# A change to a kernel

A Trainium2 kernel in raw Bass. Each change is traced through the code before it is run; then its result is given, and at the end why.

## The inputs

From the reference program:

~~~python
D_MODEL = 1024
BATCH = 1
SEQ = 1024
DEPTH = 2
GRID_W = 64
CTX_LEN = 256
F32 = jnp.float32
ALPHA = (2.0 * DEPTH) ** 0.25
BETA = (8.0 * DEPTH) ** -0.25
LN_EPS = 1e-5
NORM_EPS = 1e-6
NEG = -1e30
GLA_HEADS = 4
GLA_DK = 64
GLA_DV = 128
GLA_RANK = 16
GLA_TAU = 16.0
GLA_CHUNK = 64
NA_HEADS = 8
NA_DH = 64
NA_KH = 8
NA_KW = 16
ML_HEADS = 4
ML_DQK = 64
ML_DV = 128
ML_CHUNK = 64
SW_HEADS = 8
SW_KV_HEADS = 2
SW_DH = 64
SW_WINDOW = 128
SW_BLOCK = 128
ROPE_BASE = 10000.0
GLA_W = GLA_HEADS * GLA_DV
NA_W = NA_HEADS * NA_DH
ML_W = ML_HEADS * ML_DV
SW_W = SW_HEADS * SW_DH
EVEN_SPLITS = (GLA_HEADS * GLA_DK, GLA_HEADS * GLA_DK, GLA_W, GLA_W, 2 * GLA_RANK, NA_W, NA_W, NA_W, NA_W)
ODD_SPLITS = (ML_HEADS * ML_DQK, ML_HEADS * ML_DQK, ML_W, ML_W, 4 * ML_HEADS, SW_W, SW_KV_HEADS * SW_DH, SW_KV_HEADS * SW_DH, SW_W)
EVEN_IN = sum(EVEN_SPLITS)
ODD_IN = sum(ODD_SPLITS)
EVEN_OUT = GLA_W + NA_W
ODD_OUT = ML_W + SW_W
N_EVEN = (DEPTH + 1) // 2
N_ODD = DEPTH // 2
def setup_inputs(seed: int = 0) -> dict:
    key = jax.random.key(seed)
    ks = jax.random.split(key, 20)
    def nrm(k, shape, scale):
        return jax.random.normal(k, shape, F32) * scale
    ml_base = jnp.stack([jnp.full((ML_HEADS,), -1.0, F32), jnp.linspace(3.0, 6.0, ML_HEADS, dtype=F32)])
    return {
        'x': nrm(ks[0], (BATCH, SEQ, D_MODEL), 1.0),
        'c': nrm(ks[1], (BATCH, D_MODEL), 1.0),
        'ctx': nrm(ks[2], (BATCH, CTX_LEN, D_MODEL), 1.0),
        'c_ctx': nrm(ks[3], (D_MODEL,), 1.0),
        'w_ada': nrm(ks[4], (DEPTH, D_MODEL, 3 * D_MODEL), 0.5 * D_MODEL ** -0.5),
        'b_ada': nrm(ks[5], (DEPTH, 3 * D_MODEL), 0.02),
        'ln_g': 1.0 + nrm(ks[6], (DEPTH, D_MODEL), 0.02),
        'ln_b': nrm(ks[7], (DEPTH, D_MODEL), 0.02),
        'w_in_even': nrm(ks[8], (N_EVEN, D_MODEL, EVEN_IN), D_MODEL ** -0.5),
        'w_out_even': nrm(ks[9], (N_EVEN, EVEN_OUT, D_MODEL), BETA * EVEN_OUT ** -0.5),
        'gla_gate_w': nrm(ks[10], (N_EVEN, 2, GLA_RANK, GLA_HEADS * GLA_DK), GLA_RANK ** -0.5),
        'gla_gate_b': 2.0 + nrm(ks[11], (N_EVEN, 2, GLA_HEADS * GLA_DK), 0.1),
        'gla_norm_g': 1.0 + nrm(ks[12], (N_EVEN, GLA_W), 0.02),
        'na_rpb': nrm(ks[13], (N_EVEN, NA_HEADS, 2 * NA_KH - 1, 2 * NA_KW - 1), 0.1),
        'w_in_odd': nrm(ks[14], (N_ODD, D_MODEL, ODD_IN), D_MODEL ** -0.5),
        'w_out_odd': nrm(ks[15], (N_ODD, ODD_OUT, D_MODEL), BETA * ODD_OUT ** -0.5),
        'ml_gate_b': ml_base[None, None] + nrm(ks[16], (N_ODD, 2, 2, ML_HEADS), 0.1),
        'ml_norm_g': 1.0 + nrm(ks[17], (N_ODD, ML_W), 0.02),
        'sw_sink': nrm(ks[18], (N_ODD, SW_HEADS), 0.5),
    }
def setup_inputs(seed=0):
    import zlib
    import numpy as np
    out = dict(_drawn_inputs(seed))
    spreads = {}
    factors = {'ctx': 3.936,
     'c_ctx': 3.433,
     'b_ada': 6.716,
     'gla_gate_w': 4.282,
     'gla_gate_b': 8.0,
     'gla_norm_g': 38.57,
     'na_rpb': 64.0,
     'ml_norm_g': 60.042,
     'sw_sink': 64.0}
    for name, (base, spread) in spreads.items():
        noise = np.random.default_rng([zlib.crc32(name.encode()), seed]).standard_normal(out[name].shape)
        drawn = base * np.exp(spread * noise) if base else spread * noise
        out[name] = jnp.asarray(drawn.astype(out[name].dtype))
    for name, factor in factors.items():
        out[name] = (out[name] * factor).astype(out[name].dtype)
    return out
~~~

## The kernel

This version passes the check below. Parts that the changes do not touch are left out, as marked.

~~~python
from collections import namedtuple
from contextlib import ExitStack
import numpy as np
import concourse.bass as bass
from concourse import mybir
ALU = mybir.AluOpType
ACT = mybir.ActivationFunctionType
AX_X = mybir.AxisListType.X
F32 = mybir.dt.float32
P = 128
D = 1024
KT = D // P
LAT = 1024
CTX = 256
T = CTX + LAT
NT = T // P
CT = CTX // P
# ... lines 18 to 22 left out
CHUNK = 64
GRID_W = 64
ROWS = LAT // GRID_W
DH = 64
QSCALE = DH ** -0.5
NEG = -1e30
# ... lines 29 to 42 left out
BIAS = _off
VW = 129
VG = 8 * 3 + CT
GATE_ROWS = 64
WBUFS = 5
# ... lines 48 to 50 left out
FAST = (((0, 256), (512, 256)), ((CTX, 192), (CTX + 384, 192)))
NORMS = ([(0, 512), (512, 512), (LAST, 256)], [(0, 0), (CTX, 384), (CTX + 384, 384), (LAST, 256)])
# ... lines 53 to 59 stand in the diff
SEL_AT = 2 * LAT
GATES_AT = SEL_AT + 12 * P
GATES_SUM_AT = GATES_AT + 32 * KT
TABLES_W = GATES_SUM_AT + P
COLS = {}
# ... lines 65 to 91 left out
        lo, hi = max(t - 1, 2), min(t + 2, NT)
        nk, ctx_first = (hi - lo) * P, t == NT - 1
        bias = 0 if ctx_first else CTX + (lo - (t - 1)) * P
# ... lines 95 to 102 left out
GATE_ORDER = [0, 1, 2, 9, 3, 8, 4, 7, 5, 6]
# ... lines 104 to 107 left out
class Slot:
    pass
def interleave(main, filler):
    out, done, other = [], 0, 0
# ... lines 112 to 137 left out
    slots, passed, done, out = sum(not marked or s[0] == "gap" for s in main), 0, 0, []
# ... lines 139 to 166 left out
def paced(l, ci, head, centre, square, scale, following=0.8):
# ... lines 168 to 175 left out
        bank, stage = Slot(), Slot()
# ... lines 177 to 187 left out
def attention(l, fills, others):
# ... lines 189 to 208 left out
    out, at = [], 0
    for j in range(4):
        last = j == 3
        to = len(steps) if last else (j + 1) * per
        weave = interleave if l else alternate
        out += weave([s for step in steps[at:to] for s in step], fills[j])
        at = to
        if not last:
            to = (j + 1) * per + 3
# ... lines 218 to 220 left out
def scans(l, fills):
# ... lines 222 to 228 left out
    out, main = [], []
    for x in range(2 * NT + 3):
        if x in (NT, NT + 3):
            out += interleave(main, fills[x > NT])
# ... lines 233 to 238 stand in the diff
            main += [("lin_chunk", two, 0), ("lin_inside", two)]
        if one:
# ... lines 241 to 268 left out
        first, middle, second, third = (Slot() for _ in range(4))
# ... lines 270 to 299 left out
    out, at, used = [], 0, 0
    for n, e in enumerate(ends):
        out += products[at:e]
        at = e
# ... lines 304 to 307 left out
ROW_PARTS = ((0, CTX + 512), (CTX + 512, T))
# ... lines 309 to 345 left out
    last = attention(1, [rq[1], rq[2], rq[3], gates[7]], gates[4:7])
# ... lines 347 to 349 left out
        at = last.index(("top", ("att", 1, j, i), unit_of(("att", 1, j, i)), 1)) + 1
# ... lines 351 to 373 left out
        at = {"mm": 5, "rope": 5, "ada": 3, "ada_turn": 3, "lin_turn": 2, "rows_turn": 2, "vgather": 3, "gates": 3, "gates_sum": 3, "fast": 5}.get(st[0])
# ... lines 375 to 389 left out
BANK_OF, FORMER, BANK_TURN, BEFORE_ATT = {}, {}, {0: -1, 1: -2}, {}
# ... lines 391 to 399 left out
WEIGHT_AT = {k: n for n, k in enumerate(PLAN)}
# ... lines 401 to 420 left out
def before(uid, n=1):
# ... lines 422 to 433 left out
TURN_FORMER = turn_banks()
def turned_by(uid, hh):
    return max(g for g, group in enumerate(turn_groups(unit_of(uid))) for item in group if item and item[0] == hh)
class Counts:
    def __init__(self, known, sems):
        self.known, self.sems, self.now, self.new = known, sems, {}, {}
    def up(self, name, *keys, by=1):
        self.now[name] = self.now.get(name, 0) + by
        for key in keys:
# ... lines 443 to 445 left out
    def at(self, key):
        name, value = self.known[key] if self.known is not None else ("vector_done", 1)
        return self.sems[name], value
    def last(self, name):
        return self.sems[name], self.now[name]
# ... lines 451 to 454 left out
def build(nc, a, known):
    with ExitStack() as stack:
        def sb(name, shape):
            return stack.enter_context(nc.sbuf_tensor(name, shape, F32))
        def bank(name, n=1):
# ... lines 460 to 462 left out
        at, up = c.at, c.up
# ... lines 464 to 470 left out
        tables = sb("tables", [P, max(TABLES_W, 2 * BIAS)])
# ... lines 472 to 474 left out
        work = sb("work", [P, 4100 + 2 * T + P + 512])
        gate_w = sb("gate_w", [P, 512])
# ... lines 477 to 483 stand in the diff
        mixed = bank("mixed", 3)
        SCB = mixed[:, 512:1536]
        turned = bank("turned", 2)
        TP = [turned[:, 0:512], turned[:, 512:1024]]
        OV = mixed[:, 0:512]
        AV = TP[1][:, 0:P]
        MI = mixed[:, 512:1024]
        PJ = [bank("proj0"), mixed[:, 1024:1536], SC[:, 0:512], SC[:, 512:1024], MI, OV]
        def const(name):
            o, n = CONST[name]
            return consts[:, o:o + n]
# ... lines 495 to 497 left out
        ident = const("ident")
        def pq(slot):
            return pair[:, slot, 0:T]
        def pk(slot):
            return pair[:, slot, T:2 * T]
        def pv(slot):
            return pair[:, slot, 2 * T:2 * T + NT * 2 * VW].rearrange("p (t h w) -> p t h w", t=NT, h=2)
# ... lines 505 to 510 left out
        def lin_slot(l, p):
            return pair_slot(("ml" if l else "gla", p))[0]
# ... lines 513 to 555 left out
        def wait_bank(pe, u):
            former = FORMER[u]
            if former is None:
                return
            if isinstance(former, tuple):
                pe.wait_ge(*at(("softmax_dve", ("att", former[1], 3, N_UNITS[former[1]] - 1))))
            else:
# ... lines 563 to 575 stand in the diff
            o = t * 512 + d * 256 + p * P
# ... lines 577 to 584 stand in the diff
        def outs_of(l):
            vw = VW if l else P
            return SC[:, :].rearrange("p (h n) -> p h n", h=2)[:, :, 0:2 * vw].rearrange("p h (x w) -> p h x w", x=2)
        def both_tiles(ap, q):
# ... lines 589 to 596 stand in the diff
        osum = [work[:, 26 * P + 2 * VW:26 * P + 2 * VW + 512], work[:, 6788:7300]]
        x_stage = [work[:, o:o + 512] for o in (0, 512, 5120, 5632)]
# ... lines 599 to 601 left out
        def two(ap):
            return ap.rearrange("p (h n) -> p h n", h=2)
        def y_tiles(q):
            lo, hi = q["t"]
# ... lines 606 to 665 left out
        def step_before(q, first=0, by=1):
            n = q["p"] * (NT - first) + q["i"] - first - by
            return None if n < 0 else (q["l"], n // (NT - first), n % (NT - first) + first)
# ... lines 669 to 779 left out
        def _(pe):
            def done(ins, *keys):
                ins.then_inc(*up("tensor_done", *keys))
# ... lines 783 to 927 left out
                done(nc.tensor.matmul(PJ[BANK_OF[u]][:, 0:n], const("perm"), vstage[:, stage % 2, 0:n], start=True,
                                      stop=True), ("proj", u))
# ... lines 930 to 970 left out
            def s_ptrans(uid, unit, g):
                former = TURN_FORMER[(uid, g)]
                if former:
                    pe.wait_ge(*at(("pt", *former)))
# ... lines 975 to 1004 left out
            def s_gate0(t):
                if t == 0:
                    pe.wait_ge(*at(("filled_lr",)))
                    pe.wait_ge(*at(("loaded", "consts")))
                    for w in ("q", "k"):
                        pe.wait_ge(*at(("filled", "gla", 0, w)))
                x = GATE_ORDER.index(t)
                if x >= 2:
                    pe.wait_ge(*at(("g", GATE_ORDER[x - 2])))
                done(nc.tensor.matmul(SC[:, x % 2 * 512:x % 2 * 512 + 512], kvT[0:97, t * P:(t + 1) * P], gate_w[0:97, :],
                                      start=True, stop=True), ("gate", t))
            def s_lin_scale(q):
                l, p, i = q["l"], q["p"], q["i"]
# ... lines 1018 to 1077 stand in the diff
                done(last, ("attend", l, p, i))
            def s_lin_inside(q):
# ... lines 1080 to 1082 left out
                pe.wait_ge(*at(("attend_done", l, p, i)))
                pe.wait_ge(*at(("lin_o", l, p, i, 0)))
                for h in range(2):
                    for x, t in enumerate(q["t"]):
                        o = (2 * h + x) * CHUNK
# ... lines 1088 to 1105 stand in the diff
                if q["wanted"]:
                    if n:
                        pe.wait_ge(*at(("inside", l, p, i)))
                    elif step_before(q, first_wanted(l)):
                        pe.wait_ge(*at(("lin_read", *step_before(q, first_wanted(l)))))
                    for x, d in enumerate(q["d"]):
                        half = n if d == 0 else 1 - n
                        o = x * P + half * CHUNK
                        for h in range(2):
                            r = slice(h * DH, (h + 1) * DH)
# ... lines 1116 to 1122 stand in the diff
                    half = n if d == 0 else 1 - n
                    r = slice(half * CHUNK, (half + 1) * CHUNK)
                    for h in range(2):
                        o = x * P + h * DH
                        last = nc.tensor.matmul(TP[half][h * DH:(h + 1) * DH, P:P + vw], buf(q, "kd")[r, o:o + DH],
                                                pv(slot)[r, t, h, 0:vw], start=True, stop=True)
                done(last, ("update", l, p, i, n))
            def s_lin_turn(q, u):
# ... lines 1131 to 1137 left out
            def s_rows_turn(t, u):
# ... lines 1139 to 1142 left out
                for n, (x, k) in enumerate((x, k) for x in (t, t + 1) for k in (0, 6, 7)):
                    last = nc.tensor.transpose(PJ[BANK_OF[u]][:, n * GATE_ROWS:(n + 1) * GATE_ROWS],
                                               yT[0:GATE_ROWS, k, x * P:(x + 1) * P],
                                               ident[0:GATE_ROWS, 0:GATE_ROWS])
                done(last, ("proj", u))
# ... lines 1148 to 1154 stand in the diff
                if s[0] in part:
                    part[s[0]](*s[1:])
        @block.vector
        def _(dve):
            V = nc.vector
            def link(ins, *keys):
                ins.then_inc(*up("vector_done", *keys))
                dve.wait_ge(*c.last("vector_done"))
# ... lines 1163 to 1332 left out
            def s_top(uid, unit, hh):
# ... lines 1334 to 1337 left out
                if before(uid, 3):
                    dve.wait_ge(*at(("turned", before(uid, 3), turned_by(before(uid, 3), hh))))
                if l == 0 and i == 0:
                    dve.wait_ge(*at(("bias", j, hh)))
# ... lines 1342 to 1353 left out
            def s_ptrans(uid, unit, g):
                _, l, j, i = uid
                if g % 2:
                    dve.wait_ge(*at(("turned", uid, g)))
                    if before(uid, 2):
                        dve.wait_ge(*at(("pv", before(uid, 2))))
                    n = len(turn_groups(unit)[g]) * P
                    link(V.tensor_copy(prob_t[i % 2][:, 512 * g:512 * g + n], TP[1][:, 0:n]), ("pt", uid, g))
            def s_pv(uid, unit):
                _, l, j, i = uid
                dve.wait_ge(*at(("pv", uid)))
# ... lines 1365 to 1372 left out
            def s_gate0(t):
# ... lines 1374 to 1379 left out
                    link(V.memset(state[d], 0.0), *([("state0", l, p)] if d else []))
            def s_lin_scale(q):
# ... lines 1382 to 1398 stand in the diff
                if l == 0:
                    link(V.tensor_tensor(tiles(kd), ks, tiles(ekd), ALU.mult))
# ... lines 1401 to 1409 left out
                link(V.tensor_tensor(two(buf(q, "qin")), both_tiles(pq(slot), q), two(decays(q)), ALU.mult),
                     ("scale_done", l, p, i))
            def s_lin_attend(q):
                if not q["wanted"]:
                    return
                l, p, i = q["l"], q["p"], q["i"]
# ... lines 1416 to 1429 stand in the diff
                    o = x * P + half * CHUNK + (CHUNK - 1 if d == 0 else 0)
                    link(V.scalar_tensor_tensor(out=state[d][:, 0:vw], in0=state[d][:, 0:vw],
                                                scalar=decays(q)[:, o:o + 1], in1=TP[half][:, P:P + vw],
                                                op0=ALU.mult, op1=ALU.add), ("state", l, p, i, n, d))
            def s_lin_out(q):
# ... lines 1435 to 1441 stand in the diff
                if q["second"] and sum_before(q):
# ... lines 1443 to 1470 left out
            def s_lin_norm(q):
                l, p, i = q["l"], q["p"], q["i"]
                dve.wait_ge(*at(("rms", l, p, i)))
                scale = rstat[:, 4:8].unsqueeze(2).broadcast_to([P, 4, P])
                link(V.tensor_tensor(tiles(osum[i % 2]), tiles(osum[i % 2]), scale, ALU.mult), ("lin_y", l, p, i))
            def s_rows(part):
                lo, hi = ROW_PARTS[part]
                dve.wait_ge(*at(("gates_filled", hi)))
                for ci in norms_of(lo, hi - lo):
                    dve.wait_ge(*at(("spill", ci)))
                if part == 0:
                    dve.wait_ge(*at(("att_pe", 0, 3)))
# ... lines 1483 to 1499 stand in the diff
                                          R[3][f, lo - 1:lo] if part else 0.0, ALU.add, ALU.max))
                first, then = slice(CTX - 1, None, -1), slice(T - 1, CTX - 1, -1)
                if part == 0:
# ... lines 1503 to 1522 stand in the diff
                if f == 0:
# ... lines 1524 to 1547 left out
            def s_blend():
                scale, shift = mods[:, 1, 8:16, :], mods[:, 1, 0:8, :]
# ... lines 1550 to 1553 left out
            def s_next(ci, f):
# ... lines 1555 to 1557 left out
                link(V.tensor_scalar(y, y, col("ln_g", f), col("ln_b", f), ALU.mult, ALU.add), ("x_after", 0, ci, f))
# ... lines 1559 to 1565 stand in the diff
                if s[0] in part:
                    part[s[0]](*s[1:])
        @block.scalar
        def _(act):
            def link(ins, *keys):
                ins.then_inc(*up("scalar_done", *keys))
                act.wait_ge(*c.last("scalar_done"))
            def run(out, in_, func, keys=(), **kw):
                link(nc.scalar.activation(out, in_, func, **kw), *keys)
# ... lines 1575 to 1602 left out
            def s_mm(kind, dest, t0, n, u, stage, part):
# ... lines 1604 to 1647 left out
                elif dest == "kk":
                    act.wait_ge(*at(("lin_pe", False, 1)))
# ... lines 1650 to 1683 left out
            def s_ptrans(uid, unit, g):
                if g % 2:
                    return
                act.wait_ge(*at(("turned", uid, g)))
# ... lines 1688 to 1691 left out
            def s_gate0(t):
                act.wait_ge(*at(("gate", t)))
                x = GATE_ORDER.index(t)
                if x >= 2:
                    act.wait_ge(*at(("g", GATE_ORDER[x - 2])))
# ... lines 1697 to 1700 left out
            def s_lin_scale(q):
                l, p, i = q["l"], q["p"], q["i"]
                act.wait_ge(*at(("scale", l, p, i)))
                former = step_before(q, 0, 3)
# ... lines 1705 to 1730 stand in the diff
                l, p, i = q["l"], q["p"], q["i"]
                act.wait_ge(*at(("proj", u)))
                for h in range(2):
                    f = 2 * p + h
                    keys = []
                    if h:
                        keys = [("proj_free", u)]
# ... lines 1738 to 1740 left out
            def s_rows(part):
                lo, hi = ROW_PARTS[part]
# ... lines 1743 to 1771 left out
            def s_scale(l, ci, f):
                t0, n = NORMS[l][ci]
                act.wait_ge(*at(("scaled", l, ci, f)))
                if l == 0:
                    parts = [(1, 0, CTX), (0, CTX, n)] if t0 == 0 else [(0, t0, t0 + n)]
                    for w, lo, hi in parts:
                        run(hT[:, f, lo:hi], yT[:, f, lo:hi], ACT.Identity,
                            ([("h1_made", ci, f)] + ([("h1", ci)] if f == KT - 1 else [])) if w == 0 else [],
                            scale=blend[:, 0, f, w:w + 1], bias=blend[:, 1, f, w:w + 1])
                    return
# ... lines 1782 to 1788 stand in the diff
                if s[0] in part:
                    part[s[0]](*s[1:])
        @block.gpsimd
        def _(pool):
            def s_ptrans(uid, unit, g):
                if uid[1] and g == len(turn_groups(unit)) - 1:
# ... lines 1795 to 1800 left out
                    pool.tensor_tensor(sums, sums, unit_tokens(yT[:, 4 + j, :], unit), ALU.mult).then_inc(
                        *up("pool_done", ("sums_gated", uid)))
            def s_recip(uid, unit):
                pool.wait_ge(*at(("recip", uid)))
                if before(uid, 2):
                    two_back = before(uid, 2)
                    pool.wait_ge(*at(("turned", two_back, len(turn_groups(unit_of(two_back))) - 1)))
# ... lines 1808 to 1815 left out
def constants():
# ... lines 1817 to 1819 left out
    near, far = s % CHUNK <= t[:, 0:CHUNK], s % CHUNK >= t[:, 0:CHUNK]
    parts = {
        "ident": np.eye(P), "ones": np.ones((P, P)),
# ... lines 1823 to 1829 stand in the diff
    perm = np.zeros((P, P))
# ... lines 1831 to 1851 left out
        where = (pos // GRID_W if r % DH < DH // 2 else pos % GRID_W).astype(np.float32)
# ... lines 1853 to 1870 left out
        for to, fr in starts:
# ... lines 1872 to 1900 left out
    return np.stack([columns(k).reshape(KT, P, P).transpose(1, 0, 2) for k in PLAN + FIRST]), np.ascontiguousarray(lr)
# ... lines 1902 to 1912 left out
        lo = o + (CTX if r else 0)
# ... lines 1914 to 1959 left out
~~~

## The check

Each version is built for the chip and then run in the instruction-level simulator with its race detector on. The run must end, and the outputs must be finite and agree with the reference within bounds. A version can fail by a data race, a semaphore race, a deadlock, NaN or inf, wrong values, a read of memory that it has not written, or a refusal by the build. The simulator fills memory that was never written with NaN and refuses most reads of bytes that still belong to an earlier tile.

## Change 1, to the kernel above

~~~diff
--- before.py
+++ after.py
@@ -53,7 +53,7 @@
 CONST = {}
 _off = 0
 for _name, _w in (("ident", P), ("tri_f", P), ("tri_b", P), ("stri_f", P), ("stri_b", P), ("ones", P),
-                  ("mask", 3 * CHUNK), ("add", 3 * CHUNK), ("perm", P), ("band", 3 * P + 2 * CTX)):
+                  ("mask", 3 * CHUNK), ("add", 3 * P), ("perm", P), ("band", 3 * P + 2 * CTX)):
     CONST[_name] = (_off, _w)
     _off += _w
 CONST_W = _off
@@ -233,6 +233,14 @@
             main = []
         now, one, two, three = (steps[x - y] if 0 <= x - y < 2 * NT else None for y in range(4))
         turned = three and three["second"] and three["wanted"]
+        if l:
+            main += [("lin_norm", three)] * bool(turned) + ([("ml_update", two), ("ml_past", two)] if two else [])
+            main += [("ml_scale", now)] * bool(now) + [("ml_attend", one)] * bool(one)
+            main += [("ml_keys", now), ("ml_mask", now)] if now else []
+            main += [("ml_inside", two)] * bool(two) + [("lin_turn", three, Slot())] * bool(turned)
+            main += [("lin_out", two)] * bool(two) + [("lin_square", two)] * bool(two and two["second"] and two["wanted"])
+            main += [("lin_mul", now)] * bool(now) + [("gap",)]
+            continue
         if turned:
             main.append(("lin_square", three))
         if two:
@@ -477,7 +485,7 @@
         tokc = sb("tokc", [P, NT, 3, 8])
         rows2 = work[0:GATE_ROWS, 4100:4100 + 2 * T].rearrange("p (a b) -> p a b", a=2)
         blend = sb("blend", [P, 2, KT, 2])
-        rowm = sb("rowm", [GATE_ROWS, T // CHUNK])
+        rowm = sb("rowm", [GATE_ROWS, NT])
         stat = sb("stat", [P, 4, 8])
         rstat = sb("rstat", [P, 16])
         SC = bank("scores", 2)
@@ -563,13 +571,17 @@
                 pe.wait_ge(*at(("proj_free", former)))
         def lin(at, n=2):
             return work[:, at * P:(at + n) * P]
-        enb, ekd, kin, squares = lin(6), lin(8), lin(10), lin(24, 1)
+        enb, ekd, kin = lin(6), lin(8), lin(10)
+        def squares(l):
+            return work[:, 6660:6788] if l else lin(24, 1)
         def decays(q):
             return lin(2 * ((q["p"] * NT + q["i"]) % 3))
-        def weigh(q):
-            return lin(6 + 2 * (q["i"] % 2))
+        weigh = lin(6, 4)
         def buf(q, name):
-            return lin({"kd": 12, "qin": 16, "at": 20}[name] + 2 * (q["i"] % 2))
+            odd = q["i"] % 2
+            if q["l"]:
+                return lin(18 + 4 * odd, 4) if name == "at" else lin({"kd": 10, "qin": 14}[name] + 2 * odd)
+            return lin({"kd": 12, "qin": 16, "at": 20}[name] + 2 * odd)
         gates_of = yT[:, 4:8, :].rearrange("p k t -> p (k t)")
         gate_temp = [work[:, 4100:4612], work[:, 4612:5124]]
         def log_gates(t, d, p):
@@ -577,8 +589,10 @@
             return gates_of[:, o:o + P]
         def of_two(c):
             return mixed[:, 0:1024].rearrange("p (b n) -> p b n", b=2)[:, :, c * P:(c + 1) * P]
+        def attended():
+            return mixed[:, 0:1024].rearrange("p (b n) -> p b n", b=2)[:, :, 2 * P:4 * P]
         def keys_turned(l):
-            return of_two(3) if l else tiles(OV[:, 0:2 * P])
+            return tiles((MI if l else OV)[:, 0:2 * P])
         def out_of(l, h, x):
             vw = VW if l else P
             return SC[:, h * 512 + x * vw:h * 512 + (x + 1) * vw]
@@ -589,8 +603,9 @@
             lo, hi = q["t"]
             return ap.rearrange("p (t n) -> p t n", n=P)[:, lo:hi + 1:hi - lo, :]
         def by_heads(q, name):
-            o = CHUNK * q["d"][0]
-            return const(name)[:, o:o + 2 * CHUNK].unsqueeze(1).broadcast_to([P, 2, 2 * CHUNK])
+            w = P if q["l"] else CHUNK
+            o = w * q["d"][0]
+            return const(name)[:, o:o + 2 * w].unsqueeze(1).broadcast_to([P, 2, 2 * w])
         def tiles(ap):
             return ap.rearrange("p (x n) -> p x n", n=P)
         state = [work[:, 26 * P + d * VW:26 * P + (d + 1) * VW] for d in range(2)]
@@ -1018,60 +1033,116 @@
                 if i == 0:
                     for w in ("q", "k", "v0"):
                         pe.wait_ge(*at(("filled", "ml" if l else "gla", p, w)))
-                    if l:
-                        pe.wait_ge(*at(("rows_turned", NT - 2)))
-                        pe.wait_ge(*at(("tables",)))
-                if l == 0 and p == 0:
+                if p == 0:
                     for t in q["t"]:
                         pe.wait_ge(*at(("g", t)))
                 if step_before(q):
                     pe.wait_ge(*at(("scale_act", *step_before(q))))
                     pe.wait_ge(*at(("scale_done", *step_before(q))))
-                former = step_before(q)
-                if former and (not l or former[2] >= CT):
-                    pe.wait_ge(*at(("attend_done", *former)))
-                def turn_keys(x, to):
-                    t = q["t"][x]
-                    return nc.tensor.transpose(to, pk(lin_slot(l, p))[:, t * P:(t + 1) * P], ident)
-                if l:
-                    if q["wanted"]:
-                        for h in range(2):
-                            for x, (d, t) in enumerate(zip(q["d"], q["t"])):
-                                o = SEL_AT + (4 + d * 4 + 2 * p + h) * P
-                                for half in range(2):
-                                    r = slice(half * CHUNK, (half + 1) * CHUNK)
-                                    nc.tensor.matmul(OV[r, (2 * h + x) * CHUNK:(2 * h + x + 1) * CHUNK],
-                                                     tables[0:GATE_ROWS, o:o + CHUNK],
-                                                     rows2[:, 0, t * P + half * CHUNK:t * P + (half + 1) * CHUNK],
-                                                     start=True, stop=True)
-                    done(turn_keys(0, OV[:, 384:512]), ("spread", p, i))
-                    for x, (d, t) in enumerate(zip(q["d"], q["t"])):
-                        o = SEL_AT + (2 * d + p) * P
-                        nc.tensor.matmul(MI[:, x * P:(x + 1) * P], tables[0:GATE_ROWS, o:o + P],
-                                         rows2[:, 1, t * P:(t + 1) * P], start=True, stop=True)
-                    done(turn_keys(1, MI[:, 384:512]), ("scale", l, p, i))
-                    return
+                    pe.wait_ge(*at(("attend_done", *step_before(q))))
                 for x, (d, t) in enumerate(zip(q["d"], q["t"])):
                     g = log_gates(t, d, p)
                     nc.tensor.matmul(MI[:, x * P:(x + 1) * P], g, const("tri_" + "fb"[d]), start=True, stop=True)
                     nc.tensor.matmul((OV, MI)[x][:, 384:512], const("stri_" + "fb"[d]), g, start=True, stop=True)
-                for x in range(2):
-                    last = turn_keys(x, OV[:, x * P:(x + 1) * P])
+                for x, t in enumerate(q["t"]):
+                    last = nc.tensor.transpose(OV[:, x * P:(x + 1) * P], pk(lin_slot(l, p))[:, t * P:(t + 1) * P], ident)
                 done(last, ("scale", l, p, i))
+            def s_ml_scale(q):
+                p, i = q["p"], q["i"]
+                if i == 0:
+                    for w in ("q", "k", "v0"):
+                        pe.wait_ge(*at(("filled", "ml", p, w)))
+                    pe.wait_ge(*at(("rows_turned", NT - 2)))
+                    pe.wait_ge(*at(("tables",)))
+                if step_before(q):
+                    pe.wait_ge(*at(("scale_act", *step_before(q))))
+                    pe.wait_ge(*at(("scale_done", *step_before(q))))
+                two_back = step_before(q, 0, 2)
+                if two_back and two_back[2] >= CT:
+                    pe.wait_ge(*at(("attend_done", *two_back)))
+                if q["wanted"]:
+                    for h in range(2):
+                        for x, (d, t) in enumerate(zip(q["d"], q["t"])):
+                            o = SEL_AT + (4 + d * 4 + 2 * p + h) * P
+                            last = nc.tensor.matmul(TP[0][:, (2 * h + x) * P:(2 * h + x + 1) * P], tables[0:GATE_ROWS, o:o + P],
+                                                    rows2[:, 0, t * P:(t + 1) * P], start=True, stop=True)
+                    done(last, ("spread", p, i))
+                for x, (d, t) in enumerate(zip(q["d"], q["t"])):
+                    o = SEL_AT + (2 * d + p) * P
+                    nc.tensor.matmul(OV[:, x * P:(x + 1) * P], tables[0:GATE_ROWS, o:o + P],
+                                     rows2[:, 1, t * P:(t + 1) * P], start=True, stop=True)
+            def s_ml_keys(q):
+                p, i = q["p"], q["i"]
+                for x, t in enumerate(q["t"]):
+                    last = nc.tensor.transpose(keys_turned(1)[:, x, :], pk(lin_slot(1, p))[:, t * P:(t + 1) * P], ident)
+                done(last, ("scale", 1, p, i))
+            def s_ml_past(q):
+                p, i = q["p"], q["i"]
+                if not q["wanted"]:
+                    return
+                pe.wait_ge(*at(("scale_done", 1, p, i)))
+                for d in range(2):
+                    pe.wait_ge(*at(("state", 1, p, i - 1, 1, d)))
+                if step_before(q, CT):
+                    pe.wait_ge(*at(("lin_read", *step_before(q, CT))))
+                for x, d in enumerate(q["d"]):
+                    for h in range(2):
+                        r = slice(h * DH, (h + 1) * DH)
+                        last = nc.tensor.matmul(out_of(1, h, x), buf(q, "qin")[r, x * P:(x + 1) * P], state[d][r, 0:VW],
+                                                start=(x == 0), stop=False, skip_group_check=True)
+                done(last, ("lin_o", 1, p, i, 1))
+            def s_ml_attend(q):
+                p, i = q["p"], q["i"]
+                if not q["wanted"]:
+                    return
+                pe.wait_ge(*at(("scale_done", 1, p, i)))
+                if step_before(q, CT):
+                    pe.wait_ge(*at(("attend_done", *step_before(q, CT))))
+                for x, t in enumerate(q["t"]):
+                    for h in range(2):
+                        r = slice(h * DH, (h + 1) * DH)
+                        keys, queries = (ap(lin_slot(1, p))[r, t * P:(t + 1) * P] for ap in (pk, pq))
+                        last = nc.tensor.matmul((OV, MI)[h][:, 2 * P + x * P:2 * P + (x + 1) * P], keys, queries,
+                                                start=True, stop=True)
+                done(last, ("attend", 1, p, i))
+            def s_ml_update(q):
+                p, i = q["p"], q["i"]
+                if i == NT - 1:
+                    return
+                pe.wait_ge(*at(("scale_done", 1, p, i)))
+                if i == 0:
+                    pe.wait_ge(*at(("state0", 1, p)))
+                for d in range(2) if i else ():
+                    pe.wait_ge(*at(("state", 1, p, i - 1, 1, d)))
+                for x, t in enumerate(q["t"]):
+                    for h in range(2):
+                        o = x * P + h * DH
+                        last = nc.tensor.matmul(TP[1][h * DH:(h + 1) * DH, x * VW:(x + 1) * VW], buf(q, "kd")[:, o:o + DH],
+                                                pv(lin_slot(1, p))[:, t, h, 0:VW], start=True, stop=True)
+                done(last, ("update", 1, p, i, 1))
+            def s_ml_inside(q):
+                p, i = q["p"], q["i"]
+                if not q["wanted"]:
+                    return
+                pe.wait_ge(*at(("attend_done", 1, p, i)))
+                pe.wait_ge(*at(("lin_o", 1, p, i, 1)))
+                for h in range(2):
+                    for x, t in enumerate(q["t"]):
+                        o = (2 * h + x) * P
+                        last = nc.tensor.matmul(out_of(1, h, x), buf(q, "at")[:, o:o + P], pv(lin_slot(1, p))[:, t, h, 0:VW],
+                                                start=False, stop=True, skip_group_check=True)
+                done(last, ("inside", 1, p, i), *([("lin_pe", True, p)] if i == NT - 1 else []))
             def s_lin_attend(q):
                 if not q["wanted"]:
                     return
                 l, p, i = q["l"], q["p"], q["i"]
                 pe.wait_ge(*at(("scale_done", l, p, i)))
-                for x, t in enumerate(q["t"]):
+                for x in range(2):
                     for half in range(2):
-                        a, b = x * P + half * CHUNK, t * P + half * CHUNK
+                        a = x * P + half * CHUNK
                         for h in range(2):
                             r = slice(h * DH, (h + 1) * DH)
-                            if l:
-                                keys, queries = (ap(lin_slot(l, p))[r, b:b + CHUNK] for ap in (pk, pq))
-                            else:
-                                keys, queries = (ap[r, a:a + CHUNK] for ap in (kin, buf(q, "qin")))
+                            keys, queries = (ap[r, a:a + CHUNK] for ap in (kin, buf(q, "qin")))
                             last = nc.tensor.matmul((OV, MI)[h][half * CHUNK:(half + 1) * CHUNK,
                                                                     256 + x * CHUNK:256 + (x + 1) * CHUNK],
                                                     keys, queries, start=True, stop=True)
@@ -1088,18 +1159,17 @@
                         for half in range(2):
                             r = slice(half * CHUNK, (half + 1) * CHUNK)
                             last = nc.tensor.matmul(out_of(l, h, x)[r, :], buf(q, "at")[r, o:o + CHUNK],
-                                                    pv(lin_slot(l, p))[r, t, h, 0:VW if l else P], start=False,
+                                                    pv(lin_slot(l, p))[r, t, h, 0:P], start=False,
                                                     stop=False, skip_group_check=True)
                 done(last, ("inside", l, p, i))
             def s_lin_chunk(q, n):
                 l, p, i = q["l"], q["p"], q["i"]
-                slot, vw = lin_slot(l, p), (VW if l else P)
+                slot, vw = lin_slot(l, p), P
                 if n == 0:
                     pe.wait_ge(*at(("scale_done", l, p, i)))
                 if n == 0 and i == 0:
                     pe.wait_ge(*at(("state0", l, p)))
-                    if l == 0:
-                        pe.wait_ge(*at(("g", GATE_ORDER[-1])))
+                    pe.wait_ge(*at(("g", GATE_ORDER[-1])))
                 else:
                     for d in range(2):
                         pe.wait_ge(*at(("state", l, p, *((i, 0) if n else (i - 1, 1)), d)))
@@ -1116,7 +1186,7 @@
                             last = nc.tensor.matmul(out_of(l, h, x)[half * CHUNK:(half + 1) * CHUNK, :],
                                                     buf(q, "qin")[r, o:o + CHUNK], state[d][r, 0:vw], start=(n == 0),
                                                     stop=(n == 1), skip_group_check=True)
-                    done(last, ("lin_o", l, p, i, n), *([("lin_pe", bool(l), p)] if i == NT - 1 and n else []))
+                    done(last, ("lin_o", l, p, i, n), *([("lin_pe", False, p)] if i == NT - 1 and n else []))
                 if i == NT - 1 and n == 1:
                     return
                 for x, (d, t) in enumerate(zip(q["d"], q["t"])):
@@ -1148,7 +1218,8 @@
             part = {"setup": s_setup, "ada": s_ada, "ada_turn": s_ada_turn, "early": s_early,
                     "mm": s_mm, "fast": s_fast, "gates": s_gates, "gates_sum": s_gates_sum, "rope": s_rope, "vgather": s_vgather, "scores": s_scores,
                     "ptrans": s_ptrans, "pv": s_pv, "gate0": s_gate0,
-                    "lin_scale": s_lin_scale, "lin_attend": s_lin_attend,
+                    "lin_scale": s_lin_scale, "lin_attend": s_lin_attend, "ml_scale": s_ml_scale, "ml_keys": s_ml_keys,
+                    "ml_past": s_ml_past, "ml_attend": s_ml_attend, "ml_update": s_ml_update, "ml_inside": s_ml_inside,
                     "lin_inside": s_lin_inside, "lin_chunk": s_lin_chunk, "lin_turn": s_lin_turn, "rows_turn": s_rows_turn,
                     "column_sum": s_column_sum, "centre": s_centre, "square_sum": s_square_sum}
             for s in SCHEDULE:
@@ -1382,17 +1453,41 @@
                 l, p, i = q["l"], q["p"], q["i"]
                 if i == 0 and p == 0:
                     clear_state(l, p)
-                if l and q["wanted"]:
-                    dve.wait_ge(*at(("spread", p, i)))
-                    link(V.tensor_tensor(two(weigh(q)), two(OV[:, 0:2 * P]), by_heads(q, "add"), ALU.add),
-                         ("masked", p, i))
+            def s_ml_mask(q):
+                if q["wanted"]:
+                    dve.wait_ge(*at(("spread", q["p"], q["i"])))
+                    link(V.tensor_tensor(two(weigh), two(TP[0]), by_heads(q, "add"), ALU.add), ("masked", q["p"], q["i"]))
+            def s_ml_attend(q):
+                p, i = q["p"], q["i"]
+                if not q["wanted"]:
+                    return
+                dve.wait_ge(*at(("weighed", p, i)))
+                dve.wait_ge(*at(("attend", 1, p, i)))
+                if (p, i) != (1, NT - 1):
+                    dve.wait_ge(*at(("scale", *step_before(q, 0, -1))))
+                if step_before(q, CT, 2):
+                    dve.wait_ge(*at(("inside", *step_before(q, CT, 2))))
+                link(V.tensor_tensor(two(buf(q, "at")), attended(), two(weigh), ALU.mult), ("attend_done", 1, p, i))
+            def s_ml_update(q):
+                p, i = q["p"], q["i"]
+                if i == NT - 1:
+                    return
+                dve.wait_ge(*at(("update", 1, p, i, 1)))
+                if q["wanted"]:
+                    dve.wait_ge(*at(("lin_o", 1, p, i, 1)))
+                for x, d in enumerate(q["d"]):
+                    o = x * P + (P - 1 if d == 0 else 0)
+                    link(V.scalar_tensor_tensor(out=state[d][:, 0:VW], in0=state[d][:, 0:VW], scalar=decays(q)[:, o:o + 1],
+                                                in1=TP[1][:, x * VW:(x + 1) * VW], op0=ALU.mult, op1=ALU.add),
+                         ("state", 1, p, i, 1, d))
             def s_lin_mul(q):
                 l, p, i = q["l"], q["p"], q["i"]
                 slot = lin_slot(l, p)
                 dve.wait_ge(*at(("scale_act", l, p, i)))
                 former = step_before(q, 0, 2)
                 if former:
-                    dve.wait_ge(*at(("update", *former, 0 if former[2] == NT - 1 else 1)))
+                    if l == 0 or former[2] < NT - 1:
+                        dve.wait_ge(*at(("update", *former, 0 if former[2] == NT - 1 else 1)))
                     if former[2] == NT - 1:
                         dve.wait_ge(*at(("lin_o", *former, 1)))
                 kd, ks = buf(q, "kd"), keys_turned(l)
@@ -1416,14 +1511,13 @@
                 dve.wait_ge(*at(("attend", l, p, i)))
                 if step_before(q, first_wanted(l), 2):
                     dve.wait_ge(*at(("inside", *step_before(q, first_wanted(l), 2))))
-                other = two(weigh(q)) if l else by_heads(q, "mask")
-                link(V.tensor_tensor(two(buf(q, "at")), of_two(2), other, ALU.mult),
+                link(V.tensor_tensor(two(buf(q, "at")), of_two(2), by_heads(q, "mask"), ALU.mult),
                      ("attend_done", l, p, i))
             def s_lin_chunk(q, n):
                 l, p, i = q["l"], q["p"], q["i"]
                 if i == NT - 1 and n == 1:
                     return
-                vw = VW if l else P
+                vw = P
                 dve.wait_ge(*at(("update", l, p, i, n)))
                 for x, d in enumerate(q["d"]):
                     half = n if d == 0 else 1 - n
@@ -1435,7 +1529,7 @@
                 l, p, i = q["l"], q["p"], q["i"]
                 if not q["wanted"]:
                     return
-                dve.wait_ge(*at(("lin_o", l, p, i, 1)))
+                dve.wait_ge(*at(("inside", l, p, i) if l else ("lin_o", l, p, i, 1)))
                 keys = [("lin_read", l, p, i)] + ([("lin_dve", bool(l), p)] if i == NT - 1 else [])
                 if i == NT - 1 and p == 0:
                     clear_state(l, 1)
@@ -1483,17 +1577,17 @@
                     for slot in range(2):
                         link(V.memset(pv(slot)[:, :, :, P:VW], 1.0), ("v_ones", slot))
                 R = [yT[0:GATE_ROWS, k, :] for k in range(KT)]
-                C = [x.rearrange("p (c n) -> p c n", n=CHUNK) for x in R]
+                C = [x.rearrange("p (c n) -> p c n", n=P) for x in R]
                 link(V.scalar_tensor_tensor(out=R[2][:, lo:hi], in0=R[1][:, lo:hi], scalar=-1.0, in1=R[1][:, lo:hi],
                                             op0=ALU.mult, op1=ALU.min), ("rows_abs", part))
                 dve.wait_ge(*at(("rows_log", part)))
                 link(V.scalar_tensor_tensor(out=R[1][:, lo:hi], in0=R[1][:, lo:hi], scalar=0.0, in1=R[2][:, lo:hi],
                                             op0=ALU.min, op1=ALU.subtract))
                 f, b = slice(0, 32), slice(32, 64)
-                chunks, back = slice(lo // CHUNK, hi // CHUNK), slice(hi - 1, lo - 1 if lo else None, -1)
+                chunks, back = slice(lo // P, hi // P), slice(hi - 1, lo - 1 if lo else None, -1)
                 link(V.memset(R[4][:, lo:hi], 1.0))
                 link(V.memset(C[4][f, chunks, 0], 0.0))
-                link(V.memset(C[4][b, chunks, CHUNK - 1], 0.0))
+                link(V.memset(C[4][b, chunks, P - 1], 0.0))
                 link(V.tensor_tensor_scan(R[2][f, lo:hi], R[4][f, lo:hi], R[1][f, lo:hi], 0.0, ALU.mult, ALU.add))
                 link(V.tensor_tensor_scan(R[2][b, back], R[4][b, back], R[1][b, back], 0.0, ALU.mult, ALU.add))
                 link(V.tensor_tensor_scan(R[3][f, lo:hi], R[1][f, lo:hi], R[0][f, lo:hi],
@@ -1503,20 +1597,20 @@
                     link(V.tensor_tensor_scan(R[3][b, first], R[1][b, first], R[0][b, first], 0.0, ALU.add, ALU.max))
                     return
                 link(V.tensor_tensor_scan(R[3][b, then], R[1][b, then], R[0][b, then], R[3][b, 0:1], ALU.add, ALU.max))
-                n = T // CHUNK
+                n = NT
                 link(V.memset(rowm[:, :], 0.0))
-                link(V.tensor_copy(rowm[f, 1:n], C[3][f, 0:n - 1, CHUNK - 1]))
+                link(V.tensor_copy(rowm[f, 1:n], C[3][f, 0:n - 1, P - 1]))
                 link(V.tensor_copy(rowm[b, 0:n - 1], C[3][b, 1:n, 0]))
-                link(V.memset(rowm[b, CTX // CHUNK - 1:CTX // CHUNK], 0.0))
+                link(V.memset(rowm[b, CTX // P - 1:CTX // P], 0.0))
                 link(V.tensor_copy(rowm[b, n - 1:n], R[3][b, 0:1]))
                 link(V.tensor_tensor(R[0], R[0], R[2], ALU.subtract))
                 u = rows2[:, 0, :]
-                uc = u.rearrange("p (c n) -> p c n", n=CHUNK)
+                uc = u.rearrange("p (c n) -> p c n", n=P)
                 link(V.tensor_tensor(u, R[2], R[3], ALU.subtract))
-                m = rowm[:, :].unsqueeze(2).broadcast_to([GATE_ROWS, n, CHUNK])
-                link(V.tensor_tensor(rows2[:, 1, :].rearrange("p (c n) -> p c n", n=CHUNK), uc, m, ALU.add))
-                for r, e in ((f, CHUNK - 1), (b, 0)):
-                    ul = uc[r, :, e:e + 1].broadcast_to([32, n, CHUNK])
+                m = rowm[:, :].unsqueeze(2).broadcast_to([GATE_ROWS, n, P])
+                link(V.tensor_tensor(rows2[:, 1, :].rearrange("p (c n) -> p c n", n=P), uc, m, ALU.add))
+                for r, e in ((f, P - 1), (b, 0)):
+                    ul = uc[r, :, e:e + 1].broadcast_to([32, n, P])
                     link(V.tensor_tensor(C[6][r, :, :], C[0][r, :, :], ul, ALU.add), *([("rows_dve",)] if e == 0 else []))
             def s_centre(l, ci, f):
                 t0, n = NORMS[l][ci]
@@ -1559,7 +1653,8 @@
             part = {"setup": s_setup, "ada": s_ada, "ada_turn": s_ada_turn,
                     "modulate": s_modulate, "mm": s_mm, "fast": s_fast, "wsum": s_wsum, "tsum": s_tsum,
                     "rope": s_rope, "vgather": s_vgather, "top": s_top, "recip": s_recip, "ptrans": s_ptrans, "pv": s_pv,
-                    "gate0": s_gate0, "lin_scale": s_lin_scale, "lin_mul": s_lin_mul,
+                    "gate0": s_gate0, "lin_scale": s_lin_scale, "lin_mul": s_lin_mul, "ml_scale": s_lin_scale,
+                    "ml_mask": s_ml_mask, "ml_attend": s_ml_attend, "ml_update": s_ml_update,
                     "lin_attend": s_lin_attend, "lin_chunk": s_lin_chunk, "lin_out": s_lin_out, "lin_norm": s_lin_norm, "rows": s_rows,
                     "centre": s_centre, "square_sum": s_square_sum, "scale": s_scale, "blend": s_blend, "next": s_next}
             for s in SCHEDULE:
@@ -1705,26 +1800,38 @@
                 if former:
                     for d in range(2):
                         act.wait_ge(*at(("state", *former, 0 if former[2] == NT - 1 else 1, d)))
-                if l == 0:
-                    if step_before(q):
-                        act.wait_ge(*at(("scale_done", *step_before(q))))
-                    run(tiles(ekd), of_two(3), ACT.Exp)
-                    run(decays(q), MI[:, 0:256], ACT.Exp)
-                    run(enb, MI[:, 0:256], ACT.Exp, [("scale_act", l, p, i)], scale=-1.0)
-                    return
-                run(decays(q), MI[:, 0:256], ACT.Copy, [] if q["wanted"] else [("scale_act", l, p, i)])
-                if q["wanted"]:
-                    act.wait_ge(*at(("masked", p, i)))
-                    for x, (d, t) in enumerate(zip(q["d"], q["t"])):
-                        for h in range(2):
-                            o, hc = (2 * h + x) * CHUNK, d * 4 + 2 * p + h
-                            w = weigh(q)[:, o:o + CHUNK]
-                            run(w, w, ACT.Exp, [("scale_act", l, p, i)] if x and h else [], bias=tokc[:, t, 0, hc:hc + 1])
+                if step_before(q):
+                    act.wait_ge(*at(("scale_done", *step_before(q))))
+                run(tiles(ekd), of_two(3), ACT.Exp)
+                run(decays(q), MI[:, 0:256], ACT.Exp)
+                run(enb, MI[:, 0:256], ACT.Exp, [("scale_act", l, p, i)], scale=-1.0)
+            def s_ml_mask(q):
+                p, i = q["p"], q["i"]
+                if not q["wanted"]:
+                    return
+                act.wait_ge(*at(("masked", p, i)))
+                for x, (d, t) in enumerate(zip(q["d"], q["t"])):
+                    for h in range(2):
+                        hc = d * 4 + 2 * p + h
+                        w = weigh[:, (2 * h + x) * P:(2 * h + x + 1) * P]
+                        run(w, w, ACT.Exp, [("weighed", p, i)] if x and h else [], bias=tokc[:, t, 0, hc:hc + 1])
+            def s_ml_keys(q):
+                p, i = q["p"], q["i"]
+                act.wait_ge(*at(("scale", 1, p, i)))
+                one = step_before(q)
+                if one and one[2] >= CT:
+                    act.wait_ge(*at(("attend_done", *one)))
+                former = step_before(q, 0, 3)
+                if former:
+                    for key in ([("scale_done", *former)] if former[2] == NT - 1 else
+                                [("state", *former, 1, d) for d in range(2)]):
+                        act.wait_ge(*at(key))
+                run(decays(q), OV[:, 0:256], ACT.Copy, [("scale_act", 1, p, i)])
             def s_lin_square(q):
                 l, p, i = q["l"], q["p"], q["i"]
                 act.wait_ge(*at(("lin_sum" if l else "lin_read", l, p, i)))
                 for x in range(4):
-                    run(squares, osum[i % 2][:, x * P:(x + 1) * P], ACT.Square, accum_out=rstat[:, x:x + 1])
+                    run(squares(l), osum[i % 2][:, x * P:(x + 1) * P], ACT.Square, accum_out=rstat[:, x:x + 1])
                 run(rstat[:, 0:4], rstat[:, 0:4], ACT.Ln, scale=1.0 / P, bias=col("eps", 1))
                 run(rstat[:, 4:8], rstat[:, 0:4], ACT.Exp, [("rms", l, p, i)], scale=-0.5)
             def s_lin_turn(q, u):
@@ -1782,7 +1889,7 @@
                 run(yT[:, f, t0:t0 + n], hT[:, f, t0:t0 + n], ACT.Identity, [("x_after", l, ci, f)],
                     bias=col("ln_b", l * 8 + f))
             part = {"setup": s_setup, "early_copy": s_early_copy, "mm": s_mm, "fast": s_fast, "gates": s_gates, "gates_sum": s_gates_sum, "exp": s_exp, "ptrans": s_ptrans,
-                    "gate0": s_gate0, "lin_scale": s_lin_scale, "lin_square": s_lin_square, "lin_turn": s_lin_turn,
+                    "gate0": s_gate0, "lin_scale": s_lin_scale, "ml_mask": s_ml_mask, "ml_keys": s_ml_keys, "lin_square": s_lin_square, "lin_turn": s_lin_turn,
                     "rows": s_rows, "rows_exp": s_rows_exp, "rows_turn": s_rows_turn,
                     "centre": s_centre, "rstd": s_rstd, "scale": s_scale}
             for s in SCHEDULE:
@@ -1823,7 +1930,7 @@
         "tri_f": same * (s <= t) / GLA_TAU, "tri_b": same * (s >= t) / GLA_TAU,
         "stri_f": same * (s > t) / GLA_TAU, "stri_b": same * (s < t) / GLA_TAU,
         "mask": np.concatenate([near, far, near], 1) * 1.0,
-        "add": np.where(np.concatenate([near, far, near], 1), 0.0, NEG),
+        "add": np.where(np.concatenate([s <= t, s >= t, s <= t], 1), 0.0, NEG),
         "band": np.concatenate([np.zeros((P, CTX)), np.where(t >= s, 0.0, NEG), np.zeros((P, P)),
                                 np.where(t <= s, 0.0, NEG), np.zeros((P, CTX))], 1),
     }
~~~

### Trace

1. The diff in order.
 - Constant `add` goes from 3*64 to 3*128 columns.
 - `scans` gains a branch for l=1 with its own step order and `continue`.
 - `rowm` goes from 20 to 10 columns.
 - `squares`, `weigh`, `buf`, `attended`, `keys_turned` and `by_heads` get new places or widths.
 - PE: `s_lin_scale`, `s_lin_attend`, `s_lin_inside` and `s_lin_chunk` lose their l=1 arms. `s_ml_scale`, `s_ml_keys`, `s_ml_past`, `s_ml_attend`, `s_ml_update` and `s_ml_inside` are new.
 - DVE: `s_ml_mask`, `s_ml_attend` and `s_ml_update` are new; `s_lin_mul` and `s_lin_out` change waits; `s_rows` works in tiles of 128.
 - ACT: `s_ml_mask` and `s_ml_keys` are new. The dispatch tables and the host `add` follow.

2. SBUF layout at l=1, in units of 128 columns of `work`: decays 0..5, weigh 6..9, kd 10..13, qin 14..17, at 18..21 and 22..25, state from 26 (3328..3586). `osum[0]` is 3586..4098, rows2 4100..6660, squares 6660..6788, `osum[1]` 6788..7300. The width is 4100+2560+128+512 = 7300. No printed ranges live at l=1 overlap. The old squares at 24 would have hit the odd `at`, and it has moved. Hidden users of 6660..6788 are not visible. `consts` grows by 768 bytes and `rowm` shrinks by 40; the total cannot be formed.

3. PSUM at l=1: the spread fills `TP[0]` (4*128 = 512 columns, one bank). Decay matmuls go to OV[0:256], turned keys to MI[0:256], scores to OV and MI[256:512], updates to `TP[1]`[0:258], outputs to SC[h*512 + x*129]. Each matmul stays in one bank. Update columns overlay AV, whose users are left out.

4. Order in iteration n. PE: update(n-2), past(n-2), scale(n), attend(n-1), keys(n), inside(n-2), turn(n-3). DVE: norm(n-3), update(n-2), attend(n-1), mask(n), out(n-2), mul(n). ACT: keys(n), mask(n), turn(n-3), square(n-2). Does this cycle? PE scale(n) needs `scale_act` and `scale_done` of n-1, both an iteration old. DVE attend(n-1) needs `weighed` (old), `attend` (this iteration) and `("scale", *step_before(q, 0, -1))`, which is PE keys(n), itself without a wait. ACT keys(n) then needs `attend_done` of n-1, and DVE mask(n) needs only `spread`. DVE mul(n) needs `scale_act`(n). Every edge goes forward.

5. First trips. n=0: PE waits for the fills, `rows_turned` and tables; no spread; decays into OV, keys into MI, signal `scale`. n=1 is alike; neither is wanted, assuming wanted starts at CT=2. At x=2, update(0) waits `state0`(1,0), set by DVE `s_lin_scale` at x=0. At x=4, past(2) waits the states of i=1, updated at x=3. Attend(2) ran at x=3, with `step_before(q, CT)` = 0+2-2-1 = -1, so None. Forward again.

6. Are OV and MI free of two-engine access? The Trainium skill's PSUM page makes any two engines in one bank and quadrant a collision, even at different columns. ACT reads decays(n) from OV after `scale`(n), which follows attend(n-1) on PE, and after `attend_done`(n-1). DVE reads OV and MI for attend(n-1) after keys(n). PE next touches OV in scale(n+1), behind `scale_act`(n), `scale_done`(n) and `attend_done`(n-1) as `two_back`. MI keys(n) likewise follow `scale_done`(n-1), and old scores are covered by `attend_done`(n-2). No pair remains open.

7. The pass boundary. n=10 is (1,0): `two_back` is (0,8), attend(0,9) follows on PE, and ACT keys(10) waits `attend_done`(0,9). n=11: `two_back` is (0,9), index 9>=2, so it is waited. n=12: `two_back` is (1,0), which has no scores. At n=19 DVE attend waits no later keys, as (1,9) is excepted; PE attend(19) waits `scale_done`(19), which implies ACT's read is over.

8. `TP[0]`: can spread(n) overwrite what mask(n-1) reads, since `scale_act` is now signalled before the mask? `scale_done`(n-1) comes from DVE mul(n-1), behind mask(n-1) on DVE, whose `link` waits for completion. That closes it. `TP[1]`: update(n) waits state(n-1). At (1,0) it waits `state0`(1,1), set in `s_lin_out` of (0,9) at x=11, after `inside` of that step and DVE update (0,8) at x=10; PE needs it at x=12.

9. Buffer reuse. `weigh` is single: DVE attend(n-1) precedes mask(n) on DVE, and ACT's exp waits `masked`(n). `at` writes wait `inside` two wanted steps back; (1,2) gives 8+2-2-2 = 6, i.e. (0,8), same parity. `qin`: mul(n) waits `update`(n-2), which PE issues before past(n-2), and `scale_act`(n), which follows PE keys(n) and so past(n-2). DVE `s_ml_update`(n-2), earlier in that iteration, waits `lin_o`; for i=9 mul itself waits `lin_o`. Decays rotate by three: ACT waits both states of n-3, or `scale_done` when i=9. State is overwritten only after `lin_o`, thus after past read it.

10. Accumulation bits. Past uses `start=(x == 0)` with x outside: one clear in each SC bank, then x=1 overwrites cleared columns, and inside adds onto both. This is the skill page's first idiom: clear once per bank, disjoint columns. Past(n+1) waits `lin_read`(n), and `s_lin_out` now waits `inside` at l=1. Scores, decays and updates never accumulate, so later clears in OV, MI and `TP[1]` harm nothing.

11. Numbers. `add` is [s<=t, s>=t, s<=t], sliced at 128*d[0], giving [P,2,256] in (h,x) order; this matches spread columns (2h+x)*P, `attended()` and the `at` slices. The exponent is u_t + (I_s - F_s), non-positive where unmasked, so exp stays finite. Scans reset at column 0 or 127 of each tile. Parts 0..768 and 768..1280 are tiles 0..6 and 6..10. `rowm[b, 1]` is 0 and `rowm[b, 9]` takes R[3][b, 0], matching the backward order. The decay scalar is column 127 forward, 0 backward. Is the `SEL_AT` selector filled over all 128 columns? Each has a P-wide slot, but its fill lines are left out.

12. Norms: square(n-2) waits `lin_sum` from DVE out(n-2), which follows norm(n-3), so `rstat` is safe. x=22 has `three`=19, so the last norm and turn run. `lin_pe` True moves to inside of i=9, last on PE to use that slot. DVE operands take at most one PSUM tensor each.

13. Forecast: no fault in the printed lines. The riskiest access is DVE's two-bank score read beside ACT's decay read in OV; `attend_done` of `one` in ACT `s_ml_keys` and the wait on the next `scale` close it. Left-out selector fill, temporaries in `s_lin_out`, keys used elsewhere and the space total keep some doubt. The version should pass.

Verdict before the run: it passes the check (chance of passing: 80 in 100).

### Result

The version passed the check. It also gave the right result on a Trainium2 chip.

## Why change 1 passed

A near version failed with a data race:

~~~text
PsumBankConflict: PSUM bank conflict (core 0): PE WRITE(mixed) and the earlier DVE READ(mixed) both use PSUM bank 3, partitions 0-31, and nothing orders them: the earlier instruction is DVE instruction #1109 and engine PE is only synchronized with DVE instructions through #1106.
Prior Instruction I-11693 : DVE TensorTensor wait:S[vector_done]>=1028 out=[dt.float32@work_set+1664:[[7300, 128], [1, 128]]] in=[dt.float32@mixed_set+640:[[1536, 128], [1, 128]], dt.float32@tokc_set+226:[[240, 128], [1, 2], [0, 64]]] op=AluOpType.mult  update:S[vector_done]++1
[cut]
~~~

From that version to this one:

~~~diff
--- before.py
+++ after.py
@@ -1090,5 +1090,5 @@
                         r = slice(h * DH, (h + 1) * DH)
                         last = nc.tensor.matmul(out_of(1, h, x), buf(q, "qin")[r, x * P:(x + 1) * P], state[d][r, 0:VW],
-                                                start=True, stop=False, skip_group_check=True)
+                                                start=(x == 0), stop=False, skip_group_check=True)
                 done(last, ("lin_o", 1, p, i, 1))
             def s_ml_attend(q):
@@ -1096,5 +1096,5 @@
                 if not q["wanted"]:
                     return
-                pe.wait_ge(*at(("scale_act", 1, p, i)))
+                pe.wait_ge(*at(("scale_done", 1, p, i)))
                 if step_before(q, CT):
                     pe.wait_ge(*at(("attend_done", *step_before(q, CT))))
~~~

The tightest place is the last l=1 step, (1,9). DVE `s_lin_mul` reads the turned keys from `MI[:, 0:2 * P]` to build `kd`, while PE `s_ml_attend` writes scores at column `2 * P` of the same `MI` bank. The skill's PSUM page and the message both count by bank, so different columns do not help.

For earlier steps, PE issues `ml_scale` of the next step before this attend, and that already waits on `scale_done` of this step. After step 19 no `now` remains, so only attend's own wait orders the pair. `scale_act` comes from ACT's decay copy and says nothing about DVE's key reads of this step. `pe.wait_ge(*at(("scale_done", 1, p, i)))` waits for the signal that DVE gives after the key products.

The near version's message fits: DVE reads `mixed_set+640`, which is `MI` column 128, and writes `work_set+1664` = 13 * 128, the second tile of the odd `kd`, with `tokc` as operand. PE was synchronized only through #1106, the read was #1109. That the step is (1,9) is likely, since the message does not print it.

The other differing line, `start=(x == 0)`, prevents a separate fault: with `start=True` the x=1 matmul clears x=0's bits in that SC bank, and `s_ml_inside` would overwrite the x=0 state term. The near version has that line too, but its message reports only the race, so no run shown here displays that failure.

The trace in hindsight. Step 7 decided it: "PE attend(19) waits `scale_done`(19)" is the line the near version lacked, at the step where no later scale helps. Its stated reason, that ACT's read is over, is true but misses the main one: DVE's key reads in MI. Step 6 lists decays and scores and never pairs those key reads with attend's write, so its closing rested on an incomplete list. Step 10 closed the `start=(x == 0)` risk correctly. The result settles the left-out selector fill, the `s_lin_out` temporaries and the space total for this check, and the separate chip run gave the right result.

To carry over. When a reordered pipeline shares a PSUM bank between stages, pair every access with every later access by another engine and recheck the last step, where waits carried by the next step's instructions vanish; a signal from one engine does not cover another engine's read unless what the signalling engine had waited for, directly or through other signals, follows that read.
